# A change to a kernel

A Trainium2 kernel in raw Bass. Each change is traced through the code before it is run; then its result is given, and at the end why.

## The inputs

From the reference program:

~~~python
D_MODEL = 1024
BATCH = 1
SEQ = 256
DEPTH = 2
N_A_LAYERS = DEPTH // 2
N_B_LAYERS = DEPTH - N_A_LAYERS
RET_HEADS = 4
RET_QK_DIM = D_MODEL // RET_HEADS
RET_V_DIM = 2 * RET_QK_DIM
RET_CHUNK = 128
RET_THETA = 10000.0
RET_IN_WIDTH = 2 * RET_HEADS * RET_QK_DIM + 2 * RET_HEADS * RET_V_DIM
DIFF_HEADS = 8
DIFF_HEAD_DIM = D_MODEL // (2 * DIFF_HEADS)
DIFF_V_DIM = 2 * DIFF_HEAD_DIM
ROPE_THETA = 500000.0
ROPE_DIM = DIFF_HEAD_DIM // 4
Q_BLOCK = 128
PEER_HEADS = 8
PEER_N_KEYS = 128
PEER_N_EXPERTS = PEER_N_KEYS * PEER_N_KEYS
PEER_KEY_DIM = 256
PEER_TOPK = 16
PEER_CHUNK = 128
DN_ALPHA = (2 * DEPTH) ** 0.25
DN_BETA = (8 * DEPTH) ** -0.25
LN_EPS = 1e-5
DEPTH_2 = 1
CHUNK = 64
D_A = D_MODEL // 2
N_A = 64
H_A = D_A // N_A
LORA_W = max(32, int(round(1.8 * D_A ** 0.5 / 32)) * 32)
LORA_A = max(32, int(round(1.8 * D_A ** 0.5 / 32)) * 32)
LORA_G = max(32, int(round(0.6 * D_A ** 0.8 / 32)) * 32)
LNX_EPS = 64e-5
D_B = D_MODEL // 2
HD_B = 64
def setup_inputs(seed=0):
    out = dict(first_inputs(seed))
    for name, value in second_inputs(seed + 1).items():
        if name != "x":
            out[name + "_2"] = value
    return out
def setup_inputs(seed=0):
    import zlib
    import numpy as np
    out = dict(_drawn_inputs(seed))
    spreads = {}
    factors = {'diff_subln_g': 6.605,
     'rwkv_w_up_2': 8.0,
     'rwkv_a0_2': 5.395,
     'rwkv_k_k_2': 4.751,
     'rwkv_k_a_2': 3.59,
     'rwkv_lnx_g_2': 4.011,
     'rwkv_lnx_b_2': 8.0,
     'fox_q_norm_2': 7.01,
     'fox_k_norm_2': 7.829,
     'ffn2_norm_2': 3.04}
    for name, (base, spread) in spreads.items():
        noise = np.random.default_rng([zlib.crc32(name.encode()), seed]).standard_normal(out[name].shape)
        drawn = base * np.exp(spread * noise) if base else spread * noise
        out[name] = __import__('jax').numpy.asarray(drawn.astype(out[name].dtype))
    for name, factor in factors.items():
        out[name] = (out[name] * factor).astype(out[name].dtype)
    return out
~~~

## The kernel

This version passes the check below. Parts that the changes do not touch are left out, as marked.

~~~python
import math
from contextlib import ExitStack
import numpy as np
import concourse.bass as bass
from concourse import mybir
F32 = mybir.dt.float32
U32 = mybir.dt.uint32
FR = mybir.dt.float32r
F16 = mybir.dt.float16
ALU = mybir.AluOpType
ACT = mybir.ActivationFunctionType
AX = mybir.AxisListType.X
# ... lines 13 to 18 left out
LN_EPS = 1e-5
LNX_EPS = 64e-5
RMS_EPS = 1e-6
# ... lines 22 to 33 stand in the diff
COLS = {}
_n = 0
for _name, _w in (("ffn1", 8), ("mix", 8), ("ffn2", 8), ("mu", 14), ("w0", 4), ("a0", 4), ("kk", 4),
# ... lines 37 to 44 left out
for _name, _w in (("ident", 128), ("iota", 128), ("causal", 256), ("dcos", 16), ("dsin", 16), ("mhalf", 8),
# ... lines 46 to 53 left out
def weight_tiles():
    out = []
    def add(name, idx, by="V"):
        out.append((name, idx, by))
# ... lines 58 to 103 left out
TILE = {(name, idx): i for i, (name, idx, _) in enumerate(TILES)}
SPLIT = [i for i, (_, _, by) in enumerate(TILES) if by]
NTH = {i: m for m, i in enumerate(SPLIT)}
class Signal:
    def __init__(self, sem):
        self.sem, self.n, self.value = sem, 0, {}
    def done(self, ins, *name):
        ins.then_inc(self.sem, 1)
        self.n += 1
        if name:
            self.value[name] = self.n
# ... lines 115 to 122 left out
def b3(ap, shape, at):
    return ap.unsqueeze(at).broadcast_to(shape)
def as32(ap):
    return ap.bitcast(F32)
def program(nc, A, out):
    ctx = ExitStack()
    with ctx:
        def sb(name, n):
            return ctx.enter_context(nc.sbuf_tensor(name, [128, n], F32))
        def sem(name):
            return ctx.enter_context(nc.semaphore(name))
# ... lines 134 to 137 left out
        def sbr(name, n):
            return ctx.enter_context(nc.sbuf_tensor(name, [128, n], FR))
        W, WF = both("W", 32768)
# ... lines 141 to 144 left out
        oht, ohr = both("oht", 2048)
        ohh = nc.alloc_sbuf_tensor_at("oht_h", [128, 4096], F16, offset=nc.sbuf_base - 2048 * 4)
# ... lines 147 to 150 left out
        selT = sb("selT", 1024)
        fzt = sb("fzt", 256)
        norm_cols = sb("ncol", 64)[:, :]
        spare = sb("spare", 1024)
        low_halves = [spare[:, i * 256:i * 256 + 256] for i in range(4)]
        xT = xTr[:, :].rearrange("p (c t) -> p c t", c=8)
        x = xt[:, :].rearrange("p (a d) -> p a d", a=2)
        psum = [ctx.enter_context(nc.psum_tensor(f"ps{i}", [128, 512], F32))[:, :] for i in range(8)]
        def C(name, w=None):
            return con[:, CON[name]:CON[name] + (w or CONW[name])]
        ident = C("ident")
        iota = C("iota")
# ... lines 163 to 182 left out
        mm = Signal(sem("s_matmul"))
        hid = Signal(sem("s_hi"))
        lo_v = Signal(sem("s_lo_vector"))
        lo_p = Signal(sem("s_lo_gpsimd"))
        act = Signal(sem("s_scalar"))
        dve = Signal(sem("s_vector"))
        pool = Signal(sem("s_gpsimd"))
        s_arrive = [sem(f"s_weight{i}") for i in range(NR)]
        s_keys = sem("s_keys")
        s_first = sem("s_first")
        s_turned = [sem(f"s_turned_x{i}") for i in range(4)]
        x_turned = oht[:, :].rearrange("p (c t) -> p c t", c=8)
        idle_rows = selT[:, 0:384]
        s_aside = sem("s_aside")
        s_out = sem("s_out")
        load_sem = {}
        counting = [True]
        def at(signal, *name):
            return signal.sem, 0 if counting[0] else signal.value[name]
# ... lines 202 to 205 left out
        def loaded(name):
            return load_sem.get(name) or (s_out, 0)
        bank_of, held, before, emptied = {}, [None] * 8, {}, {}
        def ps(*name):
            return psum[bank_of[name]]
        def empties(signal, *name):
            emptied[name] = (signal.sem, signal.n)
        a_ = Area()
# ... lines 214 to 216 left out
        R_qk = [a_(512) for _ in range(2)]
        R_m1, R_m2, R_sT = a_(512), a_(512), a_(384)
        R_v, R_sg, R_yn = [[a_(512) for _ in range(2)] for _ in range(3)]
        R_st, R_mv, R_rr = a_(12), a_(4), a_(2)
        R_xq = [a_(512) for _ in range(2)]
        R_ygT = a_.parts(16)
        Wv = W[:, :].rearrange("p (a t) -> p a t", t=256)
# ... lines 224 to 239 stand in the diff
        D_nat = [a_(2048).rearrange("p (a d) -> p a d", a=2) for _ in range(3)]
        D_r = [a_(128).rearrange("p (a h d) -> p a h d", a=2, h=8) for _ in range(4)]
# ... lines 242 to 246 left out
        for tt in range(2):
# ... lines 248 to 251 left out
        D_rr = [a_(128)[:, 0:8] for _ in range(2)]
# ... lines 253 to 255 left out
        D_parts = (slice(0, 6), slice(6, 7), slice(7, 8))
        a_ = Area()
        F_xs = a_(2048).rearrange("p (a d) -> p a d", a=2)
        F_hid = a_.parts(22)
        F_t1, F_t2, F_t3 = ([oht[:, o:o + 256], oht[:, o + 256:o + 512]] for o in (512, 1024, 1536))
        M_xs = F_xs
        a_ = Area()
        M_BD = [a_(2048).rearrange("p (u n) -> p u n", u=16) for _ in range(5)]
# ... lines 264 to 278 left out
        F_ROWS = slice(96, 104)
# ... lines 280 to 283 left out
        a_ = Area(M_base)
# ... lines 285 to 348 left out
        def weave(parts):
            parts = list(parts)
            while parts:
# ... lines 352 to 357 left out
        def mm4(m):
            return b3(m, [128, 4, 128], 1)
# ... lines 360 to 365 left out
        def mm42(m):
            return mask(m).unsqueeze(1).unsqueeze(1).broadcast_to([128, 4, 2, 64])
        def groups(k):
            return (k % 2 * 2, k % 2 * 2 + 1)
        def inverse_turn(n):
            if n < 5:
                return [(0, n - 1)] if n else []
# ... lines 373 to 380 stand in the diff
                b = min(among, key=lambda k: taken[k])
                taken[b] = max(taken) + 1
                bank_of[name], before[name] = b, held[b]
                held[b] = name
                if before[name] is not None and not counting[0]:
                    pe.wait_ge(*emptied[before[name]])
                return psum[b]
            def keep_busy(b, n):
                for _ in range(n):
                    pe.transpose(b[:, 0:128], ident, ident)
            def parts(stage, src, nchunk, among=tuple(range(8)), first=0, ready=None, late=(), idle=0, fill=0):
                if ready is None:
                    for c in range(first, nchunk, 2):
                        b = bank(stage, "T", c, among=among)
# ... lines 395 to 398 left out
                        for j in range(2):
                            for tt in range(2):
                                ins = pe.transpose(b[:, j * 256 + tt * 128:j * 256 + tt * 128 + 128], src(tt, c + j), ident)
                        mm.done(ins, stage, "T", c)
                    return
                bs = {c: bank(stage, "T", c, among=among) for c in range(first, nchunk, 2)}
# ... lines 405 to 488 left out
            def mat_t(tiles, stage, *name, among=tuple(range(8)), first=False, behind=None):
                b = bank(*name, among=among)
                for j, i in enumerate(tiles):
                    n = NTH[i] % NH
                    o = b[:, j * 256:j * 256 + 256]
                    if first and j == 0 and stage == "x0":
                        first_tile(b, i, stage)
                        continue
                    pe.wait_ge(*low(i))
                    for k in range(8):
                        if first and j == 0 and k % 2 == 0:
                            pe.wait_ge(*at(dve, stage, "Tl", k))
                        h, l = hi[n][:, k * 128:k * 128 + 128], low_part[i % NR][:, k * 128:k * 128 + 128]
                        pe.matmul(o, h, xT[:, k, 0:256], start=k == 0, stop=False)
                        pe.matmul(o, h, xT[:, k, 256:512], start=False, stop=False)
                        ins = pe.matmul(o, l, xT[:, k, 0:256], start=False, stop=k == 7)
                    mm.done(ins, "eaten", i)
                    if j == 1:
                        mm.also(*name)
                    if behind is not None:
                        behind(j)
            def mat_w(i, stage, *name, first=False, among=tuple(range(8))):
                b = bank(*name, among=among)
                n = NTH[i] % NH
                turn = name[-1] % 2 == 1
                pe.wait_ge(*(low(i) if turn else at(hid, i)))
                for part in ((1, 0) if turn else (0, 1)):
                    if part and not turn:
                        pe.wait_ge(*low(i))
                    for k in range(8):
                        c = slice(k * 128, k * 128 + 128)
                        if first and part == turn and k % 2 == 0:
                            pe.wait_ge(*at(dve, stage, "Tl", k))
                        if part:
                            ins = pe.matmul(b[:, 0:256], low_part[i % NR][:, c], xT[:, k, 0:256], start=turn and k == 0, stop=k == 7,
                                            skip_group_check=True)
                        else:
                            ins = pe.matmul(b, hi[n][:, c], xT[:, k, :], start=not turn and k == 0, stop=k == 7, skip_group_check=True)
                mm.done(ins, "eaten", i)
                mm.also(*name)
# ... lines 529 to 632 left out
            def peer(l):
# ... lines 634 to 637 left out
                for i in range(2, 16):
                    mat_w(TILE["peer_q", l * 16 + i], ("peer", l), "peer_q", l, i)
                B7 = tuple(range(7))
                mm.done(pe.matmul(bank("peer_iota", l, among=(7,))[:, 0:128], ident, iota, start=True, stop=True), "peer_iota", l)
                pe.wait_ge(*at(dve, "peer_q", l, 15))
                pe.wait_ge(s_keys, 32 * (l + 1))
                for tt in range(2):
                    for g in range(4):
                        b = bank("peer_s", l, tt, g, among=B7)
                        for j in range(4):
                            hp = g * 4 + j
                            o = (hp % 8) * 128
                            ins = pe.matmul(b[:, j * 128:j * 128 + 128], P_qT[:, hp, tt * 128:tt * 128 + 128],
                                            P_keys[:, hp // 8 * UNIT + o:hp // 8 * UNIT + o + 128], start=True, stop=True)
# ... lines 652 to 679 stand in the diff
                HI4, LO4 = (4, 5, 6, 7), (0, 1, 2, 3)
                parts("diff", lambda tt, c: tok3(x, tt, c), 8, among=LO4, ready=lambda tt, half: normed(0, 1, tt, half),
                      late=[at(dve, "added", 0, 1)], fill=8)
# ... lines 683 to 688 left out
                def scores(tt, u, h):
                    own = (tt * 2 + u,)
                    kw = 128 * (tt + 1)
                    b = bank("diff_s", tt, h, among=own)
# ... lines 693 to 695 left out
                def weights(tt, u, h):
                    a2 = D_hd[tt, u][2]
                    b = bank("diff_t", tt, h, among=(tt * 2 + u,))
                    pe.wait_ge(*at(dve, "diff_a", tt, h))
                    for kb in range(tt + 1):
                        ins = pe.transpose(b[:, kb * 128:kb * 128 + 128], a2[:, kb * 128:kb * 128 + 128], ident)
                    mm.done(ins, "diff_t", tt, h)
                def outputs(tt, u, h):
                    aT = D_hd[tt, u][3]
                    ob = bank("diff_o", tt, h, among=(tt * 2 + u,))
# ... lines 706 to 777 left out
            def mixer():
# ... lines 779 to 786 left out
                def shift(i, behind=None):
# ... lines 788 to 794 left out
                    mat_t([TILE["in_shift", 2 * SHIFT[i] + j] for j in range(2)], "mix", "shift", i, among=RW, first=i == 0,
                          behind=behind)
# ... lines 797 to 1038 left out
        def scalar_program(a):
            todo = [0]
            def step(*args, name=(), **kw):
                a.wait_ge(act.sem, act.n)
                act.done(a.activation(*args, **kw), *name)
# ... lines 1044 to 1061 left out
            def normed(l, i):
# ... lines 1063 to 1068 left out
                for c in range(0, 8, 2):
                    a.wait_ge(*at(mm, stage, "T", c))
                    for j in range(2):
                        act.done(a.activation(xT[:, c + j, 0:256], j2(ps(stage, "T", c))[:, j, :], ACT.Identity,
                                              scale=norm_gain(l, i, c + j), bias=norm_bias(l, i, c + j)), stage, "Th", c)
# ... lines 1074 to 1093 left out
            def retention():
# ... lines 1095 to 1097 left out
                for h in range(4):
# ... lines 1099 to 1105 left out
                    for tt in range(2):
                        a.wait_ge(*at(mm, "ret_v", h))
                        act.done(a.activation(R_v[tt], ps("ret_v", h, tt), ACT.Copy), "ret_v", h, tt)
# ... lines 1109 to 1121 left out
            def peer(l):
# ... lines 1123 to 1125 left out
                for tt in range(2):
                    for g in range(4):
                        a.wait_ge(*at(mm, "peer_s", l, tt, g))
# ... lines 1129 to 1156 stand in the diff
                    if k == 126:
                        a.wait_ge(*at(dve, "gelu", l, 126))
                    if k >= 4:
                        a.wait_ge(*at(mm, "eaten", TILE["peer_v", l * 128 + k - 4]))
                    act.done(a.activation(P_prep[:, k % 4, 0:256], Wv[:, k, :], ACT.Copy), "prep", l, k)
                exps = {EXP_TILE[tt]: tt for tt in range(2)}
                for i in range(128):
                    if i in exps:
# ... lines 1165 to 1190 stand in the diff
                        prep(k + 2)
                    split(TILE["peer_v", l * 128 + k] + 2)
            def softmax(name, s, p, kw, mx, ss):
                a.wait_ge(*at(dve, "max", *name))
                for m in range(2):
                    act.done(a.activation(p[:, m, 0:kw], s[:, m, 0:kw], ACT.Exp, bias=mx[:, m:m + 1], scale=0.125,
                                          accum_out=ss[:, m:m + 1]), "exp", *name)
            def diff():
                normed(0, 1)
                def group(z, nb):
# ... lines 1201 to 1205 left out
                    for tt in range(2):
                        a.wait_ge(*at(mm, "diff_p", z, nb))
                        act.done(a.activation(D_nat[z][:, tt, nb * 512:nb * 512 + 512], ps("diff_p", z, nb, tt), ACT.Copy),
# ... lines 1209 to 1212 left out
                def weights(tt, u, h):
                    kw = 128 * (tt + 1)
                    a.wait_ge(*at(mm, "diff_t", tt, h))
                    act.done(a.activation(D_hd[tt, u][3][:, 0:kw], ps("diff_t", tt, h)[:, 0:kw], ACT.Copy), "diff_aT", tt, h)
# ... lines 1217 to 1293 left out
            def mixer():
# ... lines 1295 to 1299 left out
                def shifted(i):
# ... lines 1301 to 1303 left out
                    for j in range(2):
                        act.done(a.activation(M_P[:, p0 + j, :], ps("shift", i)[:, j * 256:j * 256 + 256], ACT.Identity,
                                              scale=pc("omu", p0 + j)), "shift", i)
# ... lines 1307 to 1343 left out
                a.wait_ge(act.sem, act.n)
# ... lines 1345 to 1437 left out
                def whole(n):
# ... lines 1439 to 1507 left out
        def vector_program(v):
            todo = [0]
            def step(fn, *args, name=()):
                if dve.n:
                    v.wait_ge(dve.sem, dve.n)
                dve.done(fn(*args), *name)
            def tt_(out, a, b, op, name=()):
                step(v.tensor_tensor, out, a, b, op, name=name)
# ... lines 1516 to 1520 left out
            def stt_(out, a, s, b, op0, op1, name=()):
                step(v.scalar_tensor_tensor, out, a, s, b, op0, op1, name=name)
# ... lines 1523 to 1527 left out
            def red_(out, a, op, name=()):
                step(v.tensor_reduce, out, a, AX, op, name=name)
# ... lines 1530 to 1655 left out
            def retention():
# ... lines 1657 to 1661 left out
                for h in range(4):
                    for z in range(2):
# ... lines 1664 to 1667 left out
                        v.wait_ge(*loaded("tables"))
# ... lines 1669 to 1672 left out
                        tt_(R_qk[z][:, 0:256], R_m1[:, 0:256], R_m1[:, 256:512], ALU.subtract)
# ... lines 1674 to 1689 left out
                    for tt in range(2):
                        ts_(R_yn[tt], ps("ret_y", h, tt), R_mv[:, tt * 2:tt * 2 + 1], R_rr[:, tt:tt + 1], ALU.subtract, ALU.mult)
# ... lines 1692 to 1695 left out
                    split(TILE["ret_out", i] + 2)
                    if i == 3:
                        parts(("ret", 3), 4, R_ygT[:, 12:16, :])
# ... lines 1699 to 1726 stand in the diff
                    sw = P_scw.rearrange("p (c n) -> p c n", c=16)
                    for c in range(16):
                        o = c * 16
                        if c % 4 == 0:
                            v.wait_ge(*at(act, "peer_s", l, tt, c // 4))
                        step(v.max, P_s16[:, o:o + 8], s[:, c, :])
                        step(v.max_index, P_i16u[:, o:o + 8], P_s16[:, o:o + 8], s[:, c, :])
                        step(v.match_replace, sw[:, c, :], P_s16[:, o:o + 8], s[:, c, :], -3e38)
                        joined_by(1.13)
                        step(v.max, P_s16[:, o + 8:o + 16], sw[:, c, :])
# ... lines 1737 to 1745 stand in the diff
                    step(v.tensor_copy, s2, sv[:, :, 1, :])
                    cd = P_cand.rearrange("p (h i j) -> p h i j", h=8, i=16)
                    tt_(cd, b3(sv[:, :, 0, :], [128, 8, 16, 16], 3), b3(s2, [128, 8, 16, 16], 2), ALU.add)
                    joined_by(3.1)
                    for h in range(8):
                        ch = P_cand[:, h * 256:h * 256 + 256]
                        o = h * 16
                        step(v.max, P_topv[:, o:o + 8], ch)
                        step(v.max_index, P_posu[:, o:o + 8], P_topv[:, o:o + 8], ch)
                        step(v.match_replace, P_cw, P_topv[:, o:o + 8], ch, -3e38)
                        joined_by(1.6)
                        step(v.max, P_topv[:, o + 8:o + 16], P_cw)
                        step(v.max_index, P_posu[:, o + 8:o + 16], P_topv[:, o + 8:o + 16], P_cw)
                        joined_by(1.06)
                    tv = P_topv.rearrange("p (h k) -> p h k", h=8)
                    e3 = P_ev.rearrange("p (h k) -> p h k", h=8)
                    step(v.tensor_copy, second[:, 0:8], tv[:, :, 0])
                    tt_(e3, tv, b3(second[:, 0:8], [128, 8, 16], 2), ALU.subtract, name=("gate_in", l, tt))
                    joined_by(0.5)
                    for z in range(2):
                        j = second.bitcast(U32)
                        if z == 0:
                            ts_(j, P_posu, 4, None, ALU.logical_shift_right)
                        else:
                            ts_(j, P_posu, 15, None, ALU.bitwise_and)
                        step(v.tensor_copy, P_jf[z], j)
                        eq = P_cand.rearrange("p (k j) -> p k j", j=16)
                        tt_(eq, b3(P_jf[z], [128, 128, 16], 2), b3(sixteen, [128, 128, 16], 1), ALU.is_equal)
                        joined_by(3.0)
# ... lines 1775 to 1790 stand in the diff
                    split(TILE["peer_q", l * 16 + i] + 2)
                    if i:
# ... lines 1793 to 1817 stand in the diff
                    step(v.tensor_tensor, wi, wi, ps("peer_u", l, i), ALU.mult, name=("gelu", l, i))
                    empties(dve, "peer_u", l, i)
                def prep(k):
# ... lines 1821 to 1846 stand in the diff
                    if k < 126:
                        prep(k + 2)
                    split(TILE["peer_v", l * 128 + k] + 2)
                    if k in (16, 20, 24, 28, 32):
                        next(whole, None)
# ... lines 1852 to 1856 left out
            def softmax_in(name, pt, s, kw, mask, mx):
                v.wait_ge(*at(mm, *name))
                tt_(s[:, :, 0:kw], pt.rearrange("p (m k) -> p m k", m=2)[:, :, 0:kw], b3(mask, [128, 2, kw], 1), ALU.add)
                empties(dve, *name)
                red_(mx, s[:, :, 0:kw], ALU.max)
            def diff():
                low_parts(0, 1, after=((4, TILE["diff_q", 2]), (6, TILE["diff_q", 3])))
                whole = gained(0, 1, gb_aside)
# ... lines 1865 to 1994 left out
            def mixer():
# ... lines 1996 to 2109 left out
                ones = C("bdones")[F_ROWS, 64:65].broadcast_to([8, 256])
# ... lines 2111 to 2114 left out
                def products(g):
                    def masked(name, dst, z):
                        v.wait_ge(*at(mm, name, g))
                        src = ps(name, g).rearrange("p (u z n) -> p z u n", u=4, z=2)[:, 1 - z].unsqueeze(2).broadcast_to([128, 4, 2, 64])
                        to = dst[:, g * 1024:g * 1024 + 1024].rearrange("p (u z k n) -> p z u k n", u=4, z=2, k=2)[:, z]
# ... lines 2120 to 2134 left out
                def joined(k):
                    lev = k // 2
                    for g in groups(k):
                        v.wait_ge(*at(mm, "dXT", lev, g))
                        if lev == 0:
                            v.wait_ge(*at(pool, "XT", 0, g))
                        tt_(g4(M_XT, g), g4(M_XT, g), ps("dXT", lev, g), ALU.add, name=("XT", lev + 1, g))
                        empties(dve, "dXT", lev, g)
# ... lines 2143 to 2192 left out
                def spread(n):
# ... lines 2194 to 2251 left out
                def gated(k):
                    gv = M_ga[:, k // 2, k % 2 * 512:k % 2 * 512 + 512]
                    v.wait_ge(*at(mm, "rw_out", "out", k))
                    tt_(gv, gv, ps("rw_out", k), ALU.mult)
                    empties(dve, "rw_out", k)
# ... lines 2257 to 2299 left out
        def gpsimd_program(p):
            todo = [0]
            def load(name, pairs, first=()):
                if name not in load_sem:
                    load_sem[name] = (sem(f"s_load{len(load_sem)}"), 16 * len(pairs))
# ... lines 2305 to 2308 left out
            def gains(l, i, *after):
                r = (l * 2 + i) * 2
                to = gb_aside if (l, i) == (0, 1) else gbt
                load(("gb", l, i), [(to[:, 0:1024], prow(r, 1024)), (to[:, 1024:2048], prow(r + 1, 1024))], [at(*after)])
# ... lines 2313 to 2319 left out
            def power(v, *name):
                mh = C("mhalf", 1)
                shape = list(v.shape)
                p.wait_ge(*at(dve, "var", *name))
                pool.done(p.tensor_tensor(v, v, mh.broadcast_to(shape) if len(shape) == 2 else b3(mh, shape, 1), ALU.pow),
# ... lines 2325 to 2328 left out
            def shift(l, i):
                p.wait_ge(pool.sem, pool.n)
# ... lines 2331 to 2335 left out
            def low_parts(l, i):
                stage = NEXT[l, i]
                for c in range(8):
                    if c not in BY_VECTOR:
                        p.wait_ge(*at(act, stage, "Th", c // 2 * 2))
                        p.wait_ge(*at(dve, stage, "whole", c))
                        pool.done(p.tensor_tensor(xT[:, c, 256:512], L_whole[:, c, :], as32(xT[:, c, 0:256]), ALU.subtract),
                                  stage, "Tl", c)
            def peer(l):
                low_parts(l, 0)
                for i in range(128):
                    split(TILE["peer_u", l * 128 + i] + 2)
                gains(l, 0, mm, "peer_u", l, 126)
                if l:
                    gains(l, 1, dve, "natural", l, 0)
                split(TILE["peer_v", l * 128 + 127] + 1)
                if not l:
                    load("diff", [(D_lamt, prow(9, 256))], [at(dve, "prep", 0, 127)])
                    norm_roots(0, 1)
# ... lines 2355 to 2361 left out
                p.wait_ge(pool.sem, pool.n)
                pool.done(p.tensor_tensor(xv, xv, gbt[:, 1536:2048], ALU.add), "norm", 1, 1, 1)
                power(rs_r[:, 1:2], "ln", 1, 1, 1)
            n = CONW["ident"]
            p.wait_ge(*arrived(1))
            load("tables", [(tabs[:, 0:1024], A["rtab"][:, 0:1024])])
# ... lines 2368 to 2378 left out
            for m in range(2):
                p.wait_ge(pool.sem, pool.n)
                pool.done(p.memset(D_kT[m][64 - m * 64:128 - m * 64], 0.0), "zero_k")
            p.wait_ge(pool.sem, pool.n)
# ... lines 2383 to 2398 left out
            for m in range(2):
                p.wait_ge(pool.sem, pool.n)
                pool.done(p.memset(M_fkT[m][64 - m * 64:128 - m * 64], 0.0), "zero_fox")
            p.wait_ge(pool.sem, pool.n)
# ... lines 2403 to 2405 left out
            for g in range(4):
                p.wait_ge(*at(dve, "LB", g))
                pool.done(p.tensor_tensor(blocks(g4(M_XT, g)), of_four(M_LB, g), mm42(2), ALU.mult))
                p.wait_ge(pool.sem, pool.n)
# ... lines 2410 to 2476 left out
    put("iota", np.tile(np.arange(128, dtype=f), (128, 1)))
# ... lines 2478 to 2488 left out
def tables():
    f = np.float32
    pos = np.arange(T, dtype=f)
    lin = np.linspace(0.0, 1.0, 128, dtype=f)
    fr = (f(1.0) / (f(10000.0) ** lin)).astype(f)
    ang = (pos[:, None] * fr[None, :]).astype(f)
    cos, sin = np.cos(ang).T.astype(f), np.sin(ang).T.astype(f)
    lg = np.log(f(1.0) - np.exp2(f(-5.0) - np.arange(4, dtype=f))).astype(f)
    ar = np.arange(128, dtype=f)
    ms = []
    for h in range(4):
        rel = ar[None, :] - ar[:, None]
        dm = np.where(rel >= 0, np.exp(np.maximum(rel, 0) * lg[h]), 0).astype(f)
        kd = np.exp((f(127.0) - ar) * lg[h]).astype(f)
        qd = np.exp((ar + f(1.0)) * lg[h]).astype(f)
        ms.append(np.concatenate([dm, kd[:, None] * qd[None, :], dm], 1) * f(0.0625))
    rtab = np.concatenate([cos, sin, sin, cos] + ms, 1).astype(f)
    p = np.arange(128)
    s, t = p[:, None] % 64, p[None, :] % 64
    same = p[:, None] // 64 == p[None, :] // 64
    out = [same & (s < t), same & (s <= t)]
    def lev(row, c, b):
        return same & (row // (2 * b) == c // (2 * b)) & ((row // b) % 2 == 1) & ((c // b) % 2 == 0)
    out.append(lev(t, s, 1))
    for q in range(1, 6):
        out.append(lev(t, s, 1 << q))
    mtab = np.concatenate([-out[0].astype(f), out[1].astype(f)] + [(o[:, :64] | o[:, 64:]).astype(f) for o in out[2:]], 1)
    return rtab, mtab
# ... lines 2517 to 2574 left out
        "peer_u": np.concatenate([tiles_t(v["peer_u"][l].T)
                                  for l in range(2)]),
# ... lines 2577 to 2598 left out
~~~

## The check

Each version is built for the chip and then run in the instruction-level simulator with its race detector on. The run must end, and the outputs must be finite and agree with the reference within bounds. A version can fail by a data race, a semaphore race, a deadlock, NaN or inf, wrong values, a read of memory that it has not written, or a refusal by the build. The simulator fills memory that was never written with NaN and refuses most reads of bytes that still belong to an earlier tile.

## Change 1, to the kernel above

~~~diff
--- before.py
+++ after.py
@@ -22,12 +22,14 @@
 NEG = -1e30
 DECAY = -math.exp(-0.5)
 LAM_INIT = 0.8 - 0.6 * math.exp(-0.3)
-PEER_A0 = 69
+PEER_A0 = 84
 SHIFT = (6, 2, 3, 0, 1, 4, 5)
 ROUNDS = 14
 WARM = 8
-GATE_TILE = 62
-U_WIDE = 44
+GATE_TILE = 64
+PICK_TILE = 63
+EXP_TILE = (27, 57)
+TWO_GATES = (80, 100, 112)
 TILE_US = 2.77
 JOIN_LEAD = 5.0
 GATE_SCALE = 2.0 ** 14
@@ -224,16 +226,16 @@
         a_ = Area(PEER_A0 * 256)
         P_qT = a_(4096).rearrange("p (c t) -> p c t", c=16)
         P_sc = [a_(2048) for _ in range(2)]
-        P_scw, P_cand, P_cw, P_s16, P_i16f = a_(2048), a_(2048), a_(256), a_(256), a_(256)
-        P_topv, P_ev = a_(128), a_(128)
-        P_jf = [a_(128) for _ in range(2)]
-        P_ssum, P_rinv = a_(8), a_(8)
-        P_picks = [[a_(128) for _ in range(3)] for _ in range(2)]
-        P_i16u, P_posu, P_ju = a_(256).bitcast(U32), a_(128).bitcast(U32), a_(128).bitcast(U32)
+        P_scw, P_cw, P_s16, P_topv, P_i16u = a_(2048), a_(256), a_(256), a_(128), a_(256).bitcast(U32)
+        P_cand = oht[:, :]
+        P_ev, P_jf, P_posu = selT[:, 0:128], [selT[:, o:o + 128] for o in (128, 256)], selT[:, 384:512].bitcast(U32)
+        P_iota2 = selT[:, 512:640].bitcast(F16).rearrange("p (n s) -> p n s", s=2)
+        P_ident = selT[:, 640:704].bitcast(F16)
+        P_ssum = selT[:, 704:712]
+        P_picks = [z.bitcast(F16).rearrange("p (z n) -> p z n", z=4) for z in (selT[:, 768:1024], fzt[:, :])]
         P_keys = W[:, 0:2 * UNIT]
-        sv4 = selT[:, :].rearrange("p (z t) -> p z t", z=4)
-        P_oh = [ohh[:, q * 1536:q * 1536 + 1536].rearrange("p (s z n) -> p s z n", s=4, z=3) for q in range(2)]
-        P_w16 = ohh[:, 3072:3200]
+        P_equal, P_hot = [[ohh[:, o + q * 2048:o + q * 2048 + 1024].rearrange("p (j z n s) -> p j z n s", j=2, z=2, s=2)
+                           for q in range(2)] for o in (0, 1024)]
         P_prep = ohr[:, :].rearrange("p (s t) -> p s t", s=4)
         a_ = Area()
         D_lamt, D_lp, D_ls = a_(256), a_(128), a_(128)
@@ -373,8 +375,19 @@
             return [((n - 5) // 2 + 1, g) for g in groups(n - 5)] if n < 13 else []
         def fox_turn(n):
             return [((n - 1) // 4, (n - 1) % 4)] if 0 < n < 9 else []
-        EXP_TILE, PICK_TILE = (27, 56), (42, 60)
-        P_ONES = [(GATE_TILE + 8 * j, min(GATE_TILE + 8 * j + 8, PEER_A0 + 40)) for j in range(6)]
+        FREE_AT = {100: 0, 104: 0, 108: 1, 112: 1, 116: 1, 120: 1, 124: 2}
+        P_ONES = {4 + 4 * j: GATE_TILE + 4 * j for j in range(12)}
+        P_ONES.update({52: 112, 54: 116, 56: 120, 59: 124})
+        GELU_AT = {}
+        for _i in range(0, 126, 2):
+            GELU_AT.setdefault({GATE_TILE - 6: _i + 5, GATE_TILE - 4: _i + 4}.get(_i, _i + (6 if _i < GATE_TILE - 6 else 3)), []).append(_i)
+        GATES, _g = {}, 0
+        for _i in range(GATE_TILE, 128):
+            GATES[_i] = [g for g in range(_g, _g + 1 + (_i in TWO_GATES)) if g < 64]
+            _g += len(GATES[_i])
+        def tables(l):
+            t = psum[bank_of["peer_pick", l]].bitcast(F16).rearrange("p (w j z s) -> p w j z s", w=2, z=2, s=2)
+            return t[:, 0], t[:, 1]
         def tensor_program(pe):
             taken = [-1] * 8
             def bank(*name, among=tuple(range(8))):
@@ -652,28 +665,24 @@
                         mm.done(ins, "peer_s", l, tt, g)
                 def gate(g):
                     b = bank("peer_g", l, g, among=B7)
-                    pe.wait_ge(*at(dve, "spread", l, g))
-                    pe.wait_ge(*at(act, "hot", l, g))
-                    hot = P_oh[g % 2]
-                    for s in range(4):
+                    pe.wait_ge(*at(dve, "hot", l, g))
+                    equal, hot = P_equal[g % 2], P_hot[g % 2]
+                    for t in range(4):
+                        j, q = t // 2, t % 2
                         for z in range(2):
-                            ins = pe.matmul(b[:, s * 128:s * 128 + 128], hot[:, s, 2, :], hot[:, s, 1 - z, :], start=z == 0, stop=z == 1)
+                            ins = pe.matmul(b[:, t * 128:t * 128 + 128], equal[:, j, 1, :, q], hot[:, j, z, :, q], start=z == 0, stop=z == 1)
                     mm.done(ins, "peer_g", l, g)
-                for i in range(0, 128, 2):
-                    for tt in range(2):
-                        if i == PICK_TILE[tt]:
-                            b = bank("peer_pick", l, tt, among=B7)
-                            pe.wait_ge(*at(dve, "picks", l, tt))
-                            for z in range(3):
-                                ins = pe.transpose(b[:, z * 128:z * 128 + 128], P_picks[tt][z], ident)
-                            mm.done(ins, "peer_pick", l, tt)
-                    if i < U_WIDE:
-                        for j in range(i, i + 2):
-                            mat_w(TILE["peer_u", l * 128 + j], None, "peer_u", l, j, among=B7)
-                        continue
-                    g = i - GATE_TILE
-                    mat_t([TILE["peer_u", l * 128 + i + j] for j in range(2)], None, "peer_u", l, i, among=B7,
-                          behind=(lambda j: gate(g + j)) if 0 <= g < 64 else None)
+                for i in range(128):
+                    if i == PICK_TILE:
+                        bank("peer_pick", l, among=(7,))
+                        pe.wait_ge(*at(dve, "picks", l, 1))
+                        for tt in range(2):
+                            for z in range(4):
+                                ins = pe.transpose(tables(l)[z // 2][:, tt * 64:tt * 64 + 64, z % 2, :], P_picks[tt][:, z, :], P_ident)
+                        mm.done(ins, "peer_pick", l)
+                    mat_w(TILE["peer_u", l * 128 + i], None, "peer_u", l, i, among=B7)
+                    for g in GATES.get(i, ()):
+                        gate(g)
                 mat_out(("peer_v", l), [TILE["peer_v", l * 128 + i] for i in range(128)], lambda k: P_prep[:, k % 4, :],
                         lambda k: [at(dve, "prep", l, k)])
             def diff():
@@ -1129,28 +1138,14 @@
                         act.done(a.activation(P_sc[tt][:, g * 512:g * 512 + 512], ps("peer_s", l, tt, g), ACT.Copy), "peer_s", l, tt, g)
                         empties(act, "peer_s", l, tt, g)
                 def gelu(i):
-                    if i < U_WIDE:
-                        w = W[:, i * 256:i * 256 + 512]
-                        a.wait_ge(*at(dve, "joined", l, i + 1))
-                        act.done(a.activation(w, w, ACT.Gelu_apprx_tanh), "gelu", l, i)
-                        return
-                    a.wait_ge(*at(mm, "peer_u", l, i))
-                    b = ps("peer_u", l, i)
-                    act.done(a.activation(W[:, i * 256:i * 256 + 512] if i < GATE_TILE else b, b, ACT.Gelu_apprx_tanh), "gelu", l, i)
-                    if i < GATE_TILE:
-                        empties(act, "peer_u", l, i)
+                    a.wait_ge(*at(dve, "joined", l, i + 1))
+                    w = W[:, i * 256:i * 256 + 512] if i < GATE_TILE else ps("peer_u", l, i)
+                    act.done(a.activation(w, w, ACT.Gelu_apprx_tanh), "gelu", l, i)
                 def low_half(i):
                     if i >= 4:
                         a.wait_ge(*at(dve, "joined", l, i - 4))
                     a.wait_ge(*at(mm, "peer_u", l, i))
                     act.done(a.activation(low_halves[i % 4], ps("peer_u", l, i)[:, 256:512], ACT.Copy), "low_half", l, i)
-                def scaled_hots(g):
-                    a.wait_ge(*at(dve, "equal", l, g))
-                    for q in range(2):
-                        hot, tk = P_oh[g % 2], g * 4 + q
-                        act.done(a.activation(hot[:, q, 1, :], hot[:, q, 0, :], ACT.Copy, scale=sv4[:, 3, tk:tk + 1]))
-                        a.wait_ge(act.sem, act.n)
-                        act.done(a.activation(hot[:, q, 0, :], hot[:, q, 0, :], ACT.Copy, scale=sv4[:, 2, tk:tk + 1]), "hot", l, g)
                 def prep(k):
                     if k == 0:
                         a.wait_ge(*at(dve, "gated", l, 63))
@@ -1165,26 +1160,24 @@
                         a.wait_ge(*at(dve, "gate_in", l, exps[i]))
                         act.done(a.activation(P_ev, P_ev, ACT.Exp), "gate_exp", l, exps[i])
                     split(TILE["peer_u", l * 128 + i] + 2)
-                    if i == GATE_TILE:
-                        scaled_hots(0)
-                        scaled_hots(1)
-                    if 1 <= i <= U_WIDE:
+                    if i % 2 == 0:
+                        if i:
+                            low_half(i - 1)
+                        for p in GELU_AT.get(i, ()):
+                            gelu(p)
+                    else:
+                        for p in GELU_AT.get(i, ()):
+                            gelu(p)
                         low_half(i - 1)
-                    if i % 2 == 0:
-                        if 0 <= i - 6 < U_WIDE:
-                            gelu(i - 6)
-                        if i - 2 >= U_WIDE:
-                            gelu(i - 2)
-                    if 1 < i - GATE_TILE + 1 < 64:
-                        scaled_hots(i - GATE_TILE + 1)
-                    if 46 <= i < 58 and i % 2:
-                        t0, t1 = P_ONES[(i - 47) // 2]
-                        a.wait_ge(*at(dve, "sixteen", l, 1))
-                        n = (t1 - t0) * 2
-                        act.done(a.activation(W[:, t0 * 256:t1 * 256].rearrange("p (n i) -> p n i", n=n), b3(iota, [128, n, 128], 1),
+                    if i in P_ONES:
+                        t = P_ONES[i]
+                        if t in FREE_AT:
+                            a.wait_ge(*(at(dve, "gate_in", l, 1) if FREE_AT[t] == 2 else at(dve, "sixteen", l, FREE_AT[t])))
+                        act.done(a.activation(W[:, t * 256:t * 256 + 1024].rearrange("p (n i) -> p n i", n=8), b3(iota, [128, 8, 128], 1),
                                               ACT.Identity, bias=1.0, scale=0.0), "ones", l)
                 prep(0)
                 prep(1)
+                low_half(127)
                 gelu(126)
                 for k in range(128):
                     if k < 126:
@@ -1699,28 +1692,26 @@
                 v.wait_ge(s_first, 48)
                 layer_norm_start("ret_out", 0, 0)
                 split(TILE["peer_q", 1])
+            def joined(l, i):
+                v.wait_ge(*at(act, "low_half", l, i))
+                to = W[:, i * 256:i * 256 + 256]
+                if i >= GATE_TILE:
+                    to = ps("peer_u", l, i - i % 2)[:, i % 2 * 256:i % 2 * 256 + 256]
+                tt_(to, ps("peer_u", l, i)[:, 0:256], low_halves[i % 4], ALU.add, name=("joined", l, i))
+                if i < GATE_TILE or i % 2:
+                    empties(dve, "peer_u", l, i)
             def topk(l):
                 io = ps("peer_iota", l)
                 sixteen, index, second = io[:, 0:16], io[:, 128:384], io[:, 384:512]
                 spent, joined_tiles = [0.0], [0]
-                def joined(i):
-                    v.wait_ge(*at(act, "low_half", l, i))
-                    tt_(W[:, i * 256:i * 256 + 256], ps("peer_u", l, i)[:, 0:256], low_halves[i % 4], ALU.add, name=("joined", l, i))
-                    empties(dve, "peer_u", l, i)
                 def joined_by(us):
                     spent[0] += us
-                    while joined_tiles[0] < U_WIDE and spent[0] > JOIN_LEAD + TILE_US * joined_tiles[0]:
-                        joined(joined_tiles[0])
+                    while joined_tiles[0] < GATE_TILE and spent[0] > JOIN_LEAD + TILE_US * joined_tiles[0]:
+                        joined(l, joined_tiles[0])
                         joined_tiles[0] += 1
                         spent[0] += 0.45
-                def picked(tt):
-                    v.wait_ge(*at(mm, "peer_pick", l, tt))
-                    b, t = ps("peer_pick", l, tt), slice(tt * 128, tt * 128 + 128)
-                    step(v.tensor_copy, sv4[:, 0:2, t], b[:, 0:256].rearrange("p (z t) -> p z t", z=2))
-                    step(v.tensor_copy, P_w16, b[:, 256:384])
-                    step(v.tensor_copy, sv4[:, 3, t], P_w16)
-                    tt_(sv4[:, 2, t], b[:, 256:384], sv4[:, 3, t], ALU.subtract, name=("picked", l, tt))
-                    empties(dve, "peer_pick", l, tt)
+                step(v.tensor_copy, P_iota2, b3(iota, [128, 128, 2], 2))
+                step(v.tensor_copy, P_ident, ident)
                 v.wait_ge(*at(mm, "peer_iota", l))
                 for tt in range(2):
                     s = P_sc[tt].rearrange("p (c n) -> p c n", c=16)
@@ -1737,9 +1728,6 @@
                         step(v.max_index, P_i16u[:, o + 8:o + 16], P_s16[:, o + 8:o + 16], sw[:, c, :])
                         joined_by(0.73)
                     step(v.tensor_copy, index, P_i16u, name=("sixteen", l, tt))
-                    if tt:
-                        picked(0)
-                        joined_by(1.8)
                     sv = P_s16.rearrange("p (h z n) -> p h z n", h=8, z=2)
                     iv = index.rearrange("p (h z n) -> p h z n", h=8, z=2)
                     s2 = second.rearrange("p (h n) -> p h n", h=8)
@@ -1775,16 +1763,19 @@
                         eh = P_cand.rearrange("p (h k j) -> p h k j", h=8, k=16)
                         tt_(eh, eh, b3(iv[:, :, z, :], [128, 8, 16, 16], 2), ALU.mult)
                         joined_by(2.35)
-                        red_(P_picks[tt][z], eq, ALU.add)
+                        with nc.allow_low_precision(reason="an index is a whole number under 128"):
+                            red_(P_picks[tt][:, z, :], eq, ALU.add)
                         joined_by(2.35)
                     v.wait_ge(*at(act, "gate_exp", l, tt))
                     red_(P_ssum, e3, ALU.add)
                     step(v.reciprocal, second[:, 0:8], P_ssum)
-                    stt_(P_picks[tt][2].rearrange("p (h k) -> p h k", h=8), e3, GATE_SCALE, b3(second[:, 0:8], [128, 8, 16], 2),
-                         ALU.mult, ALU.mult, name=("picks", l, tt))
-                    joined_by(1.0)
-                assert joined_tiles[0] == U_WIDE
-                picked(1)
+                    stt_(e3, e3, GATE_SCALE, b3(second[:, 0:8], [128, 8, 16], 2), ALU.mult, ALU.mult)
+                    step(v.tensor_copy, P_picks[tt][:, 2, :], P_ev)
+                    tt_(P_picks[tt][:, 3, :], P_ev, P_picks[tt][:, 2, :], ALU.subtract, name=("picks", l, tt))
+                    if tt:
+                        empties(dve, "peer_iota", l)
+                    joined_by(1.6)
+                return joined_tiles[0]
             def peer(l):
                 low_parts(l, 0)
                 for i in range(16):
@@ -1793,25 +1784,16 @@
                         halves(P_qT[:, i - 1, :], "peer_q", l, i - 1, done=("peer_q", l, i - 1))
                 halves(P_qT[:, 15, :], "peer_q", l, 15, done=("peer_q", l, 15))
                 split(TILE["peer_u", l * 128 + 2])
-                topk(l)
-                io = ps("peer_iota", l)[:, 0:128]
+                first = topk(l)
                 def one_hots(g):
-                    hot = P_oh[g % 2]
-                    if g < 2:
-                        v.wait_ge(*at(dve, "picked", l, 1))
-                        v.wait_ge(*at(mm, "peer_iota", l))
-                    else:
-                        v.wait_ge(*at(mm, "peer_g", l, g - 2))
-                    t = slice(g * 4, g * 4 + 4)
-                    of_two = sv4[:, 0:2, t].rearrange("p z s -> p s z")[:, 0:2].unsqueeze(3).broadcast_to([128, 2, 2, 128])
-                    dve.done(v.tensor_tensor(hot[:, 0:2, 0:3:2, :], io.unsqueeze(1).unsqueeze(1).broadcast_to([128, 2, 2, 128]), of_two,
+                    v.wait_ge(*(at(mm, "peer_g", l, g - 2) if g >= 2 else at(mm, "peer_pick", l)))
+                    index, gates = (z[:, g * 2:g * 2 + 2] for z in tables(l))
+                    equal, shape = P_equal[g % 2], [128, 2, 2, 128, 2]
+                    dve.done(v.tensor_tensor(equal, P_iota2.unsqueeze(1).unsqueeze(1).broadcast_to(shape), index.unsqueeze(3).broadcast_to(shape),
                                              ALU.is_equal), "equal", l, g)
-                    dve.done(v.tensor_tensor(hot[:, 2:4, 2, :], b3(io, [128, 2, 128], 1), b3(sv4[:, 1, g * 4 + 2:g * 4 + 4], [128, 2, 128], 2),
-                                             ALU.is_equal))
-                    for q in range(2, 4):
-                        tk = g * 4 + q
-                        dve.done(v.scalar_tensor_tensor(hot[:, q, 0:2, :], b3(io, [128, 2, 128], 1), sv4[:, 0, tk:tk + 1],
-                                                        b3(sv4[:, 2:4, tk], [128, 2, 128], 2), ALU.is_equal, ALU.mult), "spread", l, g)
+                    v.wait_ge(dve.sem, dve.n)
+                    dve.done(v.tensor_tensor(P_hot[g % 2], equal[:, :, 0].unsqueeze(2).broadcast_to(shape), gates.unsqueeze(3).broadcast_to(shape),
+                                             ALU.mult), "hot", l, g)
                 def weigh(i):
                     v.wait_ge(*at(act, "gelu", l, i))
                     wi = W[:, i * 256:i * 256 + 512]
@@ -1821,26 +1803,34 @@
                     v.wait_ge(*at(act, "prep", l, k))
                     hi_part = P_prep[:, k % 4, :]
                     dve.done(v.tensor_tensor(hi_part[:, 256:512], Wv[:, k, :], as32(hi_part[:, 0:256]), ALU.subtract), "prep", l, k)
-                one_hots(0)
-                one_hots(1)
-                step(v.memset, W[:, P_ONES[-1][1] * 256:], 1.0)
-                v.wait_ge(*at(act, "ones", l))
-                v.wait_ge(*at(act, "gelu", l, GATE_TILE - 2))
-                for g in range(64):
+                def gated(g):
                     wg = Wv[:, :, g * 4:g * 4 + 4]
                     v.wait_ge(*at(mm, "peer_g", l, g))
                     stt_(wg, ps("peer_g", l, g).rearrange("p (s a) -> p a s", s=4), 1.0 / GATE_SCALE, wg, ALU.mult, ALU.mult,
                          name=("gated", l, g))
                     empties(dve, "peer_g", l, g)
-                    if g < 62:
-                        one_hots(g + 2)
-                    if g % 2 == 0 and g:
-                        weigh(GATE_TILE + g - 2)
-                empties(dve, "peer_iota", l)
-                for i in range(GATE_TILE + 62, 126, 2):
-                    weigh(i)
+                for i in range(first, GATE_TILE - 1):
+                    joined(l, i)
+                one_hots(0)
+                one_hots(1)
+                joined(l, GATE_TILE - 1)
+                v.wait_ge(*at(act, "ones", l))
+                v.wait_ge(*at(act, "gelu", l, GATE_TILE - 2))
+                for i in range(GATE_TILE, 127):
+                    for g in GATES[i]:
+                        gated(g)
+                        if g == GATES[i][0]:
+                            joined(l, i)
+                        if g < 62:
+                            one_hots(g + 2)
+                    if not GATES[i]:
+                        joined(l, i)
+                    if i % 2 == 0 and i > GATE_TILE:
+                        weigh(i - 2)
+                empties(dve, "peer_pick", l)
                 prep(0)
                 prep(1)
+                joined(l, 127)
                 weigh(126)
                 whole = gained(l, 0, gbt)
                 for k in range(127):
~~~

### Trace

1. The diff, in order.
- Constants: `PEER_A0` 69→84, `GATE_TILE` 62→64, single `PICK_TILE`, `EXP_TILE` (27, 57), `TWO_GATES`; `U_WIDE` goes.
- Layout: `P_cand` moves to `oht`; `P_ev`, `P_jf`, `P_posu`, fp16 iota and identity, and one pick set move to `selT`; the other pick set goes to `fzt`. `P_equal`/`P_hot` fill `ohh`.
- Schedules `FREE_AT`, `P_ONES`, `GELU_AT`, `GATES`; `tables(l)` views PSUM bank 7 as fp16.
- PE: gates from `equal`/`hot`, eight fp16 transposes before tile 63, `mat_w` for all 128 tiles.
- ScalarE: no scaled hots; low halves for every tile; ones in 16 blocks.
- VectorE: shared `joined`, fp16 picks, new one-hots, new gate loop.

2. Space. The area starts at 84*256 = 21504: qT to 25600, `P_sc` to 29696, scw to 31744, cw to 32000, s16 to 32256, topv to 32384, i16u to 32640, within 32768. `selT`: ev 0–128, jf to 384, posu to 512, iota2 to 640, identity to 704, ssum to 712, picks 768–1024; nothing overlaps. `ohh`: equal at 0 and 2048, hot at 1024 and 3072, each 1024, total 4096. All fit.

3. Are ones written over live data? Blocks: i=4→64, ..., 24→84, ..., 40→100, 44→104, 48→108, 52→112, 54→116, 56→120, 59→124. Tiles 84–99 are qT; at i=24 `low_half(23)` has waited for `peer_u` 23, which PE issues after every `peer_s`, and matmuls complete in program order. Tiles 100–107 are `P_sc[0]` (wait `sixteen` 0). Tiles 108–123 are `P_sc[1]` and scw (wait `sixteen` 1). Tiles 124–127 hold cw, s16, topv and i16u, last read no later than `gate_in` 1, which is waited. VectorE waits for the last "ones" before `gated`. Closed.

4. Does topk deadlock against ScalarE? With S the listed work, joins obey S > 5 + 2.32n. At `gate_in` 0, S = 16*1.86+3.1+8*2.66 = 54.14, so n = 22: tiles 0–21. These need low halves up to 21, issued before iteration 27, where ScalarE waits for `gate_in` 0. Iteration 26 needs `joined` 21, which is among them. After both z trips S = 70.04, n = 29; `joined(28)` needs iteration 29, after the exp at 27, which is then free. Closed for tt=0.

5. tt=1 starts at 71.64. At `sixteen` 1, S = 101.4 and n = 42, needing iteration 42; ScalarE first waits for it at 48. At `gate_in` 1, S = 125.78, n = 53, needing iteration 53, before the wait at 57; iteration 56 needs `joined(51)`, done. The end gives S = 143.28, n = 60, returned as `first`. The removed assert against `U_WIDE` is replaced by `for i in range(first, GATE_TILE - 1)`.

6. Picks. PE before tile 63 waits for `picks` 1; VectorE until then needs tiles up to 58. Bank 7 is held by `peer_iota`, emptied at `empties(dve, "peer_iota", l)` after the last read of `second`. The fp16 view is w=2, j=128, z=2, s=2: each transpose writes runs of two halves at 4-byte boundaries. The Trainium skill's PSUM page says 2-byte transposes write whole words by pairs, and this is the form where each element lands in its place. w=0 holds the indices, w=1 the gate's high and low. The flags clear bits only, not data already transposed. Good.

7. One-hots. `one_hots(0)` waits for `peer_pick`, hence for all uses of `P_cand`, which shares bytes with `ohh`. Hot waits for equal by `v.wait_ge(dve.sem, dve.n)`. Later calls wait for `peer_g` g-2. Operands have four free dims, [2,2,128,2]; is that legal? The skill gives three 3-D patterns for tensor_tensor. Each operand folds to three or fewer: iota (j step 0, z step 0, ns), index (jz, n step 0, s), equal (j, z step 0, ns), output contiguous. Whether the builder folds them is not printed; this stays the residual doubt. One input from PSUM, one from SBUF: allowed.

8. Values. `equal[:, j, 1, :, q]` is the second index's one-hot, `hot[:, j, z, :, q]` the first times high or low gate; t = 2j+q is token 4g+t. That is the old product. Gates reach at most 2^14, finite in fp16; indices below 128 are exact, and the reduce is inside `allow_low_precision`.

9. Start of the gate loop. VectorE does joins 60–62, one-hots 0 and 1, `joined(63)`, then waits for `gelu` 62. ScalarE iteration 63 does `gelu(58)` (needs 59), 64 does `low_half(63)` then `gelu(60)`, and 65 does `gelu(62)`, needing `joined(63)`. No cycle.

10. Banks in the loop, seven in rotation. Takes u64, g0, u65, g1, u66, g2, u67, then g3 reuses u64 and waits for `weigh(64)`. VectorE does that at i=66: it needs g2, `low_half(66)` and `gelu(64)`, both at ScalarE iteration 67, needing `joined(65)` and u66. All precede g3 on PE. Middle trip: tile 80 takes g16 and g17, so u81 reuses u78 and waits for `weigh(78)` at VectorE i=80; that needs g17 (reusing g13) and `gelu(78)` at iteration 81. Then u83 reuses u80, `weigh(80)` at i=82, likewise earlier, and the pattern returns. Tiles 100 and 112 repeat it.

11. In-place joins: an even tile writes its own columns 0–255, an odd one the even bank's 256–511, after `low_half` of both. Gelu waits for the odd join, weigh for gelu, and the even bank empties only in `weigh`. No two engines share a bank at once. Ones, gate and gelu are factors, so weighing before later gates commutes.

12. Tail. 64 gates end at tile 124. i=125, 126 join; `weigh(124)` is at 126. ScalarE does prep 0 and 1 (after `gated` 63), `low_half(127)`, `gelu(126)`; VectorE does prep 0, 1, `joined(127)`, `weigh(126)` in matching order. Prep of k≥4 waits for peer_v eaten, behind VectorE's prep, itself behind `weigh(124)`. `P_prep` over `ohh` is safe after `gated` 63.

13. No fault found. The riskiest new access is PSUM reuse with held even banks, closed by `weigh(i - 2)` running before the PE take that needs it. The operands of step 7 remain the build doubt. The forecast is a pass.

Verdict before the run: it passes the check (chance of passing: 75 in 100).

### Result

The version failed with a data race.

~~~text
RaceCondition: Single-core race (core 0)
WRITE(xT) without proper synchronization with prior op READ(xT_r_56) which is PE instruction #3918, but this WRITE is only synchronized with PE instructions through #3917. The current op is SDMA packets on SWDGE queue 0 (qPoolDynamic) engines 0,1,2,3,4,5,6,7,8,9,10,11,12,13,14,15 (#5 on engine 0).
Prior Instruction I-18904 :  PE Matmult wait:S[s_lo_gpsimd]>=126 out=[dt.float32@ps0_set:[[512, 128], [1, 256]]] in=[dt.float32r@xT_r_56_set:[[4096, 128], [1, 256]], dt.float32r@ring3_r_53_set:[[1024, 128], [1, 128]]] start_tensor_calc=True stop_tensor_calc=False tile_size=(128, 128) tile_position=(0, 0) 
Current Instruction I-2050 :  PL DMACopy wait:S[s_matmul]>=304 out=[dt.float32@xT_set:[[4096, 128], [1, 1024]]] in=[dt.float32@in_prow_set:[[0, 128], [1, 1024]]] queue=qPoolDynamic mode=Copy oob_is_err=True cce_op=AluOpType.bypass single_packet=False ant_dge_precooked=False  update:S[s_load4]+=16
~~~

## Trying a fix

The current op is the Pool queue's DMA into `xT`, held by `s_matmul>=304`; the prior op is PE matmult #3918, which reads `xT_r_56`. The DMA comes from `gains(l, 0, mm, "peer_u", l, 126)`, whose `gbt` must lie in `xT`. Before the change `mat_t` took tiles 126 and 127 together and signalled "peer_u" 126 at `j == 1`, after both. Now `mat_w` signals each tile: #3917 ends tile 126, and #3918 opens tile 127. The `start_tensor_calc=True` of #3918, its `ring3` operand and its wait for `s_lo_gpsimd` fit an odd tile, which takes its low part first. The loop's switch to `mat_w` set this off. The load must wait for "peer_u" 127, the last printed reader of `xT` there. No other printed wait takes the matmul signal of 126 as the pair's end; "gelu" 126 on VectorE still follows `joined(l, 127)`.

~~~diff
--- before.py
+++ after.py
@@ -2336,5 +2336,5 @@
                 for i in range(128):
                     split(TILE["peer_u", l * 128 + i] + 2)
-                gains(l, 0, mm, "peer_u", l, 126)
+                gains(l, 0, mm, "peer_u", l, 127)
                 if l:
                     gains(l, 1, dve, "natural", l, 0)
~~~

`mm.also` records "peer_u" 127 after the tile's last matmul, and matmuls complete in program order, so every earlier read of `xT` is covered. Pool has already split its share of the `peer_u` tiles, and tile 127 needs nothing that Pool does after the load, so no cycle appears. The run built and had reached the end of the first layer's up tiles. The down projection and the second layer are unseen and may hide another fault. Chance of passing: 85 in 100.

The patched version passed the check.

The pass confirms that waiting for tile 127's matmuls orders the load's write behind the read, and that no second fault was hidden within the check, which is not a run on a chip. The patch cures the fault. It gives up only the load's overlap with tile 127's matmuls and undoes no line of the change. That `gbt` lies in `xT` is not in a printed line; it rests on the message.

## Why change 1 failed

The rule that decides the case comes from the message: a write must be ordered after an earlier read of the same bytes. Before the change, the pair was what protected the reads of tile 127. `if j == 1: mm.also(*name)` in `mat_t` filed the even tile's name only once both tiles were multiplied. The Trainium skill's TensorE page says matmuls complete in program order, so a wait on the last tile covers the reads before it too.

A chip would be exposed as well: the overview page calls unsynchronised access to the same memory a real hazard, and gain values could enter tile 127's product (not run).

The trace in hindsight. No step visited the waits, outside the hunks, on a signal name that kept its spelling but changed in what it covers. Step 1 recorded "`mat_w` for all 128 tiles", and the later steps followed banks, one-hots and joins. Step 3 used one wait on ("peer_u", l, i), that of `low_half`, but no step listed all of them or asked what the name now covers.

The GpSimd program's call of `gains` was printed and untouched by the diff. A load that waits for a matmul suggests that matmuls read the bytes it overwrites, and `mat_w` shows those reads as `xT[:, k, 0:256]` and `xT[:, k, :]`.

Step 12 traced the tail on VectorE and ScalarE but left GpSimd out, so the "No fault found" of step 13 did not rest on that engine's waits. The patched version changes only the name that this one wait uses.

To carry over. When a change replaces paired work by single tiles, list every wait on the signal names that the pairs used to file, unchanged lines included, and check that each still covers the last tile that reads the guarded buffer.
